# A change to a kernel

A Trainium2 kernel in Tile. Each change is traced through the code before it is run; then its result is given, and at the end why.

## The reference

~~~python
import jax, jax.numpy as jnp
from jax import lax
import numpy as np
D_MODEL = 1024
BATCH = 1
SEQ = 512
DEPTH = 1
CHUNK = 64
DN_HEADS = 8
DN_HEAD_DIM = 128
DN_WIDTH = DN_HEADS * DN_HEAD_DIM
DN_CONV = 4
CM_WIDTH = D_MODEL
CM_KERNEL = 31
N_BRANCH = 2
FFN_HIDDEN = -(-8 * D_MODEL // (3 * 256)) * 256
EPS = 1e-6
SPLITS = (DN_WIDTH, 2 * DN_WIDTH, 3 * DN_WIDTH, 4 * DN_WIDTH,
          4 * DN_WIDTH + DN_HEADS, 4 * DN_WIDTH + 2 * DN_HEADS,
          4 * DN_WIDTH + 2 * DN_HEADS + 2 * CM_WIDTH)
IN_COLS = 4 * DN_WIDTH + 2 * DN_HEADS + 2 * CM_WIDTH + N_BRANCH * D_MODEL
kernel_name = "hybrid_gdn_conformer_gated_block"
def rmsnorm(x, w):
    x32 = x.astype(jnp.float32)
    y = x32 * lax.rsqrt(jnp.mean(x32 * x32, axis=-1, keepdims=True) + EPS)
    return y.astype(x.dtype) * w
def layernorm(x, w, b):
    x32 = x.astype(jnp.float32)
    mu = jnp.mean(x32, axis=-1, keepdims=True)
    xc = x32 - mu
    y = xc * lax.rsqrt(jnp.mean(xc * xc, axis=-1, keepdims=True) + EPS)
    return y.astype(x.dtype) * w + b
def l2norm(x):
    return x * lax.rsqrt(jnp.sum(x * x, axis=-1, keepdims=True) + EPS)
def causal_depthwise_conv(x, w):
    K = w.shape[0]
    return lax.conv_general_dilated(
        x, w[:, None, :], window_strides=(1,), padding=[(K - 1, 0)],
        dimension_numbers=("NWC", "WIO", "NWC"), feature_group_count=x.shape[-1])
def gated_delta_rule_chunked(q, k, v, g, beta):
    q, k, v, g, beta = (t.astype(jnp.float32) for t in (q, k, v, g, beta))
    B, T, H, DK = q.shape
    DV = v.shape[-1]
    N = T // CHUNK
    chunk = lambda t: jnp.moveaxis(t.reshape(B, N, CHUNK, H, *t.shape[3:]), 3, 2)
    q = chunk(q) * (DK ** -0.5)
    k, v, g, beta = chunk(k), chunk(v), chunk(g), chunk(beta)
    gc = jnp.cumsum(g, axis=-1)
    idx = jnp.arange(CHUNK)
    tril = idx[:, None] >= idx[None, :]
    strict = idx[:, None] > idx[None, :]
    decay = jnp.exp(jnp.where(tril, gc[..., :, None] - gc[..., None, :], -jnp.inf))
    kk = jnp.einsum("bnhid,bnhjd->bnhij", k, k)
    m_low = jnp.where(strict, beta[..., :, None] * kk * decay, 0.0)
    t_mat = m_low + jnp.eye(CHUNK, dtype=jnp.float32)
    rhs = jnp.concatenate([v * beta[..., None], k * (beta * jnp.exp(gc))[..., None]], axis=-1)
    sol = lax.linalg.triangular_solve(t_mat, rhs, left_side=True, lower=True, unit_diagonal=True)
    u, w = sol[..., :DV], sol[..., DV:]
    attn = jnp.einsum("bnhid,bnhjd->bnhij", q, k) * decay
    q_dec = q * jnp.exp(gc)[..., None]
    g_last = gc[..., -1]
    k_dec = k * jnp.exp(g_last[..., None] - gc)[..., None]
    xs = tuple(jnp.moveaxis(t, 1, 0) for t in (u, w, attn, q_dec, k_dec, jnp.exp(g_last)))
    def step(S, xs_c):
        u_c, w_c, a_c, qd_c, kd_c, el_c = xs_c
        v_new = u_c - jnp.einsum("bhcd,bhde->bhce", w_c, S)
        o_c = jnp.einsum("bhcd,bhde->bhce", qd_c, S) + jnp.einsum("bhij,bhje->bhie", a_c, v_new)
        S = S * el_c[..., None, None] + jnp.einsum("bhcd,bhce->bhde", kd_c, v_new)
        return S, o_c
    S0 = jnp.zeros((B, H, DK, DV), jnp.float32)
    _, o = lax.scan(step, S0, xs)
    o = jnp.moveaxis(o, 0, 1)
    return jnp.moveaxis(o, 2, 3).reshape(B, T, H, DV)
def setup_inputs(seed: int = 0) -> dict:
    key = jax.random.key(seed)
    ks = jax.random.split(key, 24)
    L = DEPTH
    nrm = lambda k, shape, fan_in: jax.random.normal(k, shape, jnp.float32) * (fan_in ** -0.5)
    gain = lambda k, shape: 1.0 + 0.02 * jax.random.normal(k, shape, jnp.float32)
    small = lambda k, shape: 0.01 * jax.random.normal(k, shape, jnp.float32)
    dt = jnp.exp(jax.random.uniform(ks[7], (L, DN_HEADS), jnp.float32, np.log(1e-3), np.log(1e-1)))
    return {
        "x": jax.random.normal(ks[0], (BATCH, SEQ, D_MODEL), jnp.float32),
        "norm1_w": gain(ks[1], (L, D_MODEL)),
        "w_in": nrm(ks[2], (L, D_MODEL, IN_COLS), D_MODEL),
        "b_glu": small(ks[3], (L, 2 * CM_WIDTH)),
        "b_gates": small(ks[4], (L, N_BRANCH * D_MODEL)),
        "dn_conv_w": nrm(ks[5], (L, DN_CONV, 3 * DN_WIDTH), DN_CONV),
        "dn_A_log": jnp.log(jax.random.uniform(ks[6], (L, DN_HEADS), jnp.float32, 1.0, 16.0)),
        "dn_dt_bias": dt + jnp.log(-jnp.expm1(-dt)),
        "dn_norm_w": gain(ks[8], (L, DN_HEAD_DIM)),
        "dn_w_o": nrm(ks[9], (L, DN_WIDTH, D_MODEL), DN_WIDTH),
        "cm_dw_w": nrm(ks[10], (L, CM_KERNEL, CM_WIDTH), CM_KERNEL),
        "cm_dw_b": small(ks[11], (L, CM_WIDTH)),
        "cm_ln_w": gain(ks[12], (L, CM_WIDTH)),
        "cm_ln_b": small(ks[13], (L, CM_WIDTH)),
        "cm_w_pw2": nrm(ks[14], (L, CM_WIDTH, D_MODEL), CM_WIDTH),
        "cm_b_pw2": small(ks[15], (L, D_MODEL)),
        "w_out": nrm(ks[16], (L, D_MODEL, D_MODEL), D_MODEL),
        "norm2_w": gain(ks[17], (L, D_MODEL)),
        "ffn_w_gate_up": nrm(ks[18], (L, D_MODEL, 2 * FFN_HIDDEN), D_MODEL),
        "ffn_w_down": nrm(ks[19], (L, FFN_HIDDEN, D_MODEL), FFN_HIDDEN),
        "norm_f_w": gain(ks[20], (D_MODEL,)),
    }
def reference(x, norm1_w, w_in, b_glu, b_gates, dn_conv_w, dn_A_log, dn_dt_bias, dn_norm_w,
              dn_w_o, cm_dw_w, cm_dw_b, cm_ln_w, cm_ln_b, cm_w_pw2, cm_b_pw2, w_out,
              norm2_w, ffn_w_gate_up, ffn_w_down, norm_f_w):
    B, T, _ = x.shape
    for l in range(DEPTH):
        h = rmsnorm(x, norm1_w[l])
        proj = h @ w_in[l]
        q, k, v, z, b_raw, a_raw, glu, gates = jnp.split(proj, SPLITS, axis=-1)
        qkv = jax.nn.silu(causal_depthwise_conv(jnp.concatenate([q, k, v], axis=-1), dn_conv_w[l]))
        q, k, v = (t.reshape(B, T, DN_HEADS, DN_HEAD_DIM) for t in jnp.split(qkv, 3, axis=-1))
        q, k = l2norm(q.astype(jnp.float32)), l2norm(k.astype(jnp.float32))
        beta = jax.nn.sigmoid(b_raw.astype(jnp.float32))
        g = -jnp.exp(dn_A_log[l].astype(jnp.float32)) * jax.nn.softplus(
            a_raw.astype(jnp.float32) + dn_dt_bias[l].astype(jnp.float32))
        o = gated_delta_rule_chunked(q, k, v, g, beta).astype(x.dtype)
        o = rmsnorm(o, dn_norm_w[l]) * jax.nn.silu(z.reshape(B, T, DN_HEADS, DN_HEAD_DIM))
        out_a = o.reshape(B, T, DN_WIDTH) @ dn_w_o[l]
        ga, gb = jnp.split(glu + b_glu[l], 2, axis=-1)
        c = ga * jax.nn.sigmoid(gb)
        c = causal_depthwise_conv(c, cm_dw_w[l]) + cm_dw_b[l]
        c = jax.nn.silu(layernorm(c, cm_ln_w[l], cm_ln_b[l]))
        out_b = c @ cm_w_pw2[l] + cm_b_pw2[l]
        gate_a, gate_b = jnp.split(jax.nn.sigmoid(gates + b_gates[l]), 2, axis=-1)
        x = x + (gate_a * out_a + gate_b * out_b) @ w_out[l]
        h2 = rmsnorm(x, norm2_w[l])
        f_gate, f_up = jnp.split(h2 @ ffn_w_gate_up[l], 2, axis=-1)
        x = x + (jax.nn.silu(f_gate) * f_up) @ ffn_w_down[l]
    return rmsnorm(x, norm_f_w)
_drawn_inputs = setup_inputs
def setup_inputs(seed=0):
    import zlib
    import numpy as np
    out = dict(_drawn_inputs(seed))
    spreads = {}
    factors = {'norm1_w': 3.893,
     'b_glu': 62.169,
     'b_gates': 23.287,
     'dn_norm_w': 33.151,
     'cm_dw_b': 44.884,
     'cm_ln_w': 57.648,
     'cm_ln_b': 200.0,
     'cm_b_pw2': 185.964,
     'norm2_w': 12.751,
     'norm_f_w': 25.656}
    for name, (base, spread) in spreads.items():
        noise = np.random.default_rng([zlib.crc32(name.encode()), seed]).standard_normal(out[name].shape)
        drawn = base * np.exp(spread * noise) if base else spread * noise
        out[name] = __import__('jax').numpy.asarray(drawn.astype(out[name].dtype))
    for name, factor in factors.items():
        out[name] = (out[name] * factor).astype(out[name].dtype)
    return out
~~~

## The kernel

This version passes the check below. Parts that the changes do not touch are left out, as marked.

~~~python
from contextlib import ExitStack, contextmanager, nullcontext
import concourse.bass as bass
from concourse import mybir
from concourse._compat import with_exitstack
F32 = mybir.dt.float32
F32R = mybir.dt.float32r
I32 = mybir.dt.int32
AF = mybir.ActivationFunctionType
ALU = mybir.AluOpType
PSUM = bass.MemoryType.PSUM
DRAM = bass.MemoryType.DRAM
P = 128
T = 512
NT = 4
D = 1024
KD = 8
H = 8
FF = 22
OFF = 1600
PAD = 416
PAD3 = 368
START = 84
ROUND = 40
EPS = 1e-6
@with_exitstack
def block_kernel(ctx, tc, a):
    nc = tc.nc
    V, S, G, PE = nc.vector, nc.scalar, nc.gpsimd, nc.tensor
    small = ctx.enter_context(tc.tile_pool(name="small", bufs=1))
    wp = ctx.enter_context(tc.tile_pool(name="wp", bufs=3))
    pas = ctx.enter_context(ExitStack())
    pa_ = pas.enter_context(tc.tile_pool(name="pA", bufs=1))
    keep = ctx.enter_context(ExitStack())
    kp = keep.enter_context(tc.tile_pool(name="keep", bufs=1))
    base = ctx.enter_context(tc.tile_pool(name="base", bufs=1, side="right"))
    hps = ctx.enter_context(ExitStack())
    hp = hps.enter_context(tc.tile_pool(name="hp", bufs=1, side="right"))
    dram = ctx.enter_context(tc.tile_pool(name="scr", bufs=2, space=DRAM))
    base.tile([P, PAD3], F32, name="pad")
    cst = base.tile([P, 7 * P + 18], F32, name="cst")
# ... lines 41 to 43 left out
    vec = small.tile([P, 90], F32, name="vec")
# ... lines 45 to 47 left out
    rowp = small.tile([P, 2, H], F32, name="rowp")
    c4w = small.tile([P, 24, 4], F32, name="c4w")
    c31w = small.tile([P, KD, 31], F32, name="c31w")
    half = small.tile([P, 1], F32, name="half")
    V.memset(half, -0.5)
    half4 = small.tile([P, NT], F32, name="half4")
    V.memset(half4, -0.5)
    root4 = base.tile([P, NT], F32, name="root4")
    V.memset(root4, 0.5)
    one = small.tile([P, 1], F32, name="one")
    V.memset(one, 1.0)
    epsc = base.tile([P, 1], F32, name="epsc")
    V.memset(epsc, EPS)
    hh = hp.tile([P, KD, T], F32R, name="hh")
    hl = hp.tile([P, KD, T], F32R, name="hl")
    hhk, hlk = ([t[:, k, :] for k in range(KD)] for t in (hh, hl))
    mark = {}
    def marked(b, kind="drain"):
        mark[b.ins.engine, kind] = b.ins
        return b
    @contextmanager
    def behind(only=None):
        with ExitStack() as st:
            for i in list(mark.values()):
                if only is None or i.engine == only:
                    st.enter_context(tc.issue_after(i))
            yield
    loads = []
    def unit(ap, pool=None):
        aps = ap if isinstance(ap, tuple) else (ap,)
        n = T * len(aps) if isinstance(ap, tuple) else 1024
        raw, hi, lo = ((pool or wp).tile([P, n if pool else 1024], t, name=x)[:, 0:n]
                       for t, x in ((F32, "raw"), (F32R, "whi"), (F32R, "wlo")))
        for i, p in enumerate(aps):
            loads.append(nc.sync.dma_start(raw[:, i * T:(i + 1) * T] if len(aps) > 1 else raw, p))
        marked(S.activation(hi, raw, AF.Copy), "unit")
        marked(V.tensor_tensor(out=lo, in0=raw, in1=hi.bitcast(F32), op=ALU.subtract), "unit")
        return hi, lo
    def split3(ps, wt, xh, xl, first, last, mv=False):
        wh, wl = wt
        terms = ((wh, xh), (wh, xl), (wl, xh))
        for i, (w, m) in enumerate(terms):
            l, r = (m, w) if mv else (w, m)
            marked(PE.matmul(ps, l, r, start=first and i == 0, stop=last and i == 2))
    def col_tile(ps, ap, xh, xl):
        hi, lo = unit(ap)
        for k in range(KD):
            s = slice(k * P, (k + 1) * P)
            split3(ps, (hi[:, s], lo[:, s]), xh[k], xl[k], k == 0, k == KD - 1)
    psm = ctx.enter_context(tc.tile_pool(name="psm", bufs=3, space=PSUM))
    wbt, bat, swt, mrt = (kp.tile([P, T], F32, name="cv", bufs=KD) for _ in range(4))
    wbs = kp.tile([P, T], F32R, name="cv", bufs=KD)
    cv = [kp.tile([P, T], F32, name="cv", bufs=KD) for _ in range(KD)]
    tp = keep.enter_context(tc.tile_pool(name="tp", bufs=2))
    ph1 = ctx.enter_context(ExitStack())
    psg = ph1.enter_context(tc.tile_pool(name="psg", bufs=2, space=PSUM))
    psb = ph1.enter_context(tc.tile_pool(name="psb", bufs=1, space=PSUM))
    pst = ph1.enter_context(tc.tile_pool(name="pst", bufs=1, space=PSUM))
    psc = ph1.enter_context(tc.tile_pool(name="psc", bufs=1, space=PSUM))
    cs = []
    FK, F0 = FF // 2, 2
    sums = {n: dram.tile([FF - F0, P, T], F32, name=n, bufs=1) for n in ("s1", "s2", "s3", "s4")}
    gu = {n: a["wgu"][r * FF + F0:(r + 1) * FF][:, :, c * T:(c + 1) * T]
          for n, r, c in (("A11", 0, 0), ("A12", 0, 1), ("A21", 1, 0), ("A22", 1, 1))}
    def begin(n, m, i):
        with tc.issue_after(loads[-1].ins):
            nc.sync.dma_start(sums[n][2 * i:2 * i + 2], gu[m][2 * i:2 * i + 2])
    def plus(n, m, i, behind_):
        with tc.issue_after(behind_.ins):
            nc.gpsimd.dma_start(sums[n][5 * i:5 * i + 5], gu[m][5 * i:5 * i + 5] if m in gu else sums[m][5 * i:5 * i + 5],
                                accum_op=ALU.add, max_dma_last_dim=2048)
    mrow = dram.tile([H, NT, P], F32, name="mrow", bufs=1)
    with tc.tile_pool(name="st", bufs=2) as st:
        st.tile([P, PAD], F32, name="pad", bufs=1)
        uh = st.tile([P, KD, T], F32R, name="uh", bufs=1)
        ul = st.tile([P, KD, T], F32R, name="ul", bufs=1)
        xt = st.tile([P, KD, T], F32, name="xt", bufs=1)
        wb = wbt[:, 0:P].rearrange("p (k c) -> p k c", k=KD)
        early = [[p.tile([P, 1024], dt, name=n, **kw) for dt, n in ((F32, "raw"), (F32R, "whi"), (F32R, "wlo"))]
                 for p, kw in ((wp, {}), (wp, {}), (st, {}), (st, {}))]
        nc.sync.dma_start(vec, a["vec"])
        nc.scalar.dma_start(ident, a["cst"][:, 0:P])
        def load(u, q):
            s = slice(256 * q, 256 * q + 256)
            nc.sync.dma_start(early[u][0][:, s], a["win"][(40, 32, 41, 33)[u]][:, s])
        for q in range(4):
            nc.sync.dma_start(xt[:, 2 * q, :], a["xt"][2 * q])
            load(0, q)
            nc.sync.dma_start(xt[:, 2 * q + 1, :], a["xt"][2 * q + 1])
            if q == 0:
                nc.sync.dma_start(wb, a["wba"])
            for u in (1, 2):
                load(u, q)
        xtok = pa_.tile([P, NT, D], F32, name="A")
# ... lines 142 to 155 left out
        bps = psg.tile([P, T], F32, name="g")
        eps_ = [p.tile([P, T], F32, name=n) for p, n in ((psm, "mm"), (psm, "mm"), (psm, "mm"), (psb, "b"))]
# ... lines 158 to 172 left out
        ss = st.tile([P, 2, NT], F32, name="rms_ss", bufs=1)
# ... lines 174 to 176 left out
        G.tensor_tensor(out=ss[:, 1], in0=ss[:, 0], in1=half4, op=ALU.pow)
        ps = psg.tile([P, 4, P], F32, name="g")
        for n in range(NT):
            PE.matmul(ps[:, n, :], ss[:, 1, n:n + 1].broadcast_to([P, P]), ident, start=True, stop=True)
        rsb = st.tile([P, T], F32, name="rsb", bufs=1)
# ... lines 182 to 188 left out
        def glu0(i):
            sg = tp.tile([P, T], F32, name="sg")
            V.tensor_tensor(out=sg, in0=eps_[2 * i], in1=rsb, op=ALU.mult)
            S.activation(sg, sg, AF.Sigmoid, bias=b_glu[:, 8 + i:9 + i])
            c = tp.tile([P, T + 30], F32, name="c", bufs=3)
            V.memset(c[:, 0:30], 0.0)
            V.tensor_tensor(out=c[:, 30:], in0=eps_[2 * i + 1], in1=rsb, op=ALU.mult)
            V.scalar_tensor_tensor(out=c[:, 30:], in0=c[:, 30:], scalar=b_glu[:, i:i + 1], in1=sg,
                                   op0=ALU.add, op1=ALU.mult)
            cs.append(c)
# ... lines 199 to 208 left out
        bap = psg.tile([P, 4, P], F32, name="g")
# ... lines 210 to 215 left out
        sm = base.tile([P, 7, NT, H], F32, name="sm")
# ... lines 217 to 239 left out
    gp = ph1.enter_context(tc.tile_pool(name="gp", bufs=1))
    Y = gp.tile([P, NT, P], F32, name="Y")
    Q1 = gp.tile([P, NT, 64], F32, name="Q1")
    Q2 = gp.tile([P, NT, 64], F32, name="Q2")
    X = gp.tile([P, NT, 64], F32, name="X")
    Xd = gp.tile([P, NT, 64], F32, name="Xd")
    Yd = gp.tile([P, NT, 32], F32, name="Yd")
    Yl = gp.tile([P, NT, 64], F32, name="Yl")
    Ye = gp.tile([P, NT, P], F32, name="Ye")
    for t in (X, Y, Q1, Q2, Xd, Yd, Yl, Ye):
        G.memset(t, 0.0)
    def proj(j):
        ps = psm.tile([P, T], F32, name="mm")
        hi, lo = unit(a["win"][j])
        for k in range(KD):
            s = slice(k * P, (k + 1) * P)
            if k:
                yield
            split3(ps, (hi[:, s], lo[:, s]), hh[:, k, :], hl[:, k, :], k == 0, k == KD - 1)
        return ps
    def conv4(j, name):
        ps = yield from proj(j)
        acc = tp.tile([P, T], F32, name="acc4")
        S.activation(acc, ps, AF.Copy, scale=c4w[:, j, 3:4])
        for k in (2, 1, 0):
            s = 3 - k
            marked(V.scalar_tensor_tensor(out=acc[:, s:], in0=ps[:, :T - s], scalar=c4w[:, j, k:k + 1],
                                          in1=acc[:, s:], op0=ALU.mult, op1=ALU.add))
        o = gp.tile([P, NT, P], F32, name=name, bufs=1 if name == "vT" else 3)
        marked(S.activation(o.rearrange("p n t -> p (n t)"), acc, AF.Silu))
        yield
        return o
    zall = pa_.tile([P, H, T], F32, name="A")
    junk = tp.tile([P, T], F32, name="pa", bufs=1)
    def tok(src, pool, tag):
        ps = pool.tile([P, 4, P], F32, name=tag)
        for n in range(NT):
            PE.transpose(ps[:, n, :], src[:, n, :], ident)
        return ps
    def decay(h):
        DT = gp.tile([P, NT, P], F32, name="DT", bufs=2)
        nc.sync.dma_start(DT.rearrange("p n t -> p (n t)"),
                          mrow[h].rearrange("n t -> (n t)").partition_broadcast(P))
        G.tensor_tensor(out=DT, in0=DT, in1=neg.rearrange("p (a t) -> p a t", a=1).broadcast_to([P, NT, P]),
                        op=ALU.add)
        for n in range(NT):
            S.activation(DT[:, n, :], DT[:, n, :], AF.Exp, bias=nmc[:, n, h:h + 1])
        return DT
    def front(h, kT, DT):
        sq = junk[:, 0:P]
        ss = gp.tile([P, 8, NT], F32, name="ss", bufs=5)
# ... lines 291 to 293 left out
        kd = gp.tile([P, 3, P], F32, name="kd", bufs=3)
        for n in range(3):
            S.activation(kd[:, n, :], ps[:, n, :], AF.Copy, scale=kdf[:, n, h:h + 1])
        kk, rk, nk, nb2, b2 = ss[:, 3], ss[:, 4], ss[:, 5], ss[:, 6], ss[:, 7]
        V.tensor_scalar(out=kk, in0=ss[:, 0], scalar1=EPS, scalar2=None, op0=ALU.add)
        V.reciprocal(out=rk, in_=kk)
        G.tensor_tensor(out=nk, in0=kk, in1=root4, op=ALU.pow)
        V.tensor_tensor(out=nb2, in0=rk, in1=nbeta[:, :, h], op=ALU.mult)
        V.tensor_tensor(out=b2, in0=rk, in1=beta[:, :, h], op=ALU.mult)
        ps = psg.tile([P, 4, P], F32, name="g")
        for n in range(NT):
            PE.matmul(ps[:, n, :], kT[:, n, :], kT[:, n, :], start=True, stop=True)
        Un = gp.tile([P, NT, P], F32, name="Un", bufs=3)
        for n in range(NT):
            S.activation(Un[:, n, :], ps[:, n, :], AF.Copy, scale=nb2[:, n:n + 1])
        G.tensor_tensor(out=Un, in0=Un, in1=DT, op=ALU.mult)
        cp = gp.tile([P, NT, 32], F32, name="cp")
# ... lines 311 to 313 left out
        cc = gp.tile([P, NT, 16], F32, name="cc")
        S.activation(cc, cp[:, :, 0:16], AF.Copy, scale=mh1)
        V.scalar_tensor_tensor(out=cc, in0=cp[:, :, 16:32], scalar=mh2, in1=cc, op0=ALU.mult, op1=ALU.add)
        sc = dram.tile([8, 16, NT, 16], F32, name="sc")
        nc.sync.dma_start(sc.rearrange("b k n c -> (b k) n c"), cc)
        U = gp.tile([P, 16, NT, 16], F32, name="U", bufs=2)
# ... lines 320 to 322 left out
        Ud = gp.tile([P, NT, P], F32, name="Ud", bufs=3)
        G.tensor_tensor(out=Ud, in0=Un, in1=mc.rearrange("p (a t) -> p a t", a=1).broadcast_to([P, NT, P]),
                        op=ALU.mult)
        y = gp.tile([P, NT, 16], F32, name="y", bufs=3)
        S.copy(out=y, in_=idc.rearrange("p (a c) -> p a c", a=1).broadcast_to([P, NT, 16]))
        for k in range(15):
            w = 15 - k
            tm = gp.tile([P, NT, 16], F32, name="ytm")
# ... lines 331 to 334 left out
    def front2(kT, qT, vT, DT, ss):
        nk = ss[:, 5]
        ps = tok(vT, psg, "g")
        Vp = gp.tile([P, NT, P], F32, name="Vp", bufs=3)
        for n in range(NT):
            S.activation(Vp[:, n, :], ps[:, n, :], AF.Copy, scale=nk[:, n:n + 1])
        ps = psg.tile([P, 4, P], F32, name="g")
        for n in range(NT):
            PE.matmul(ps[:, n, :], kT[:, n, :], qT[:, n, :], start=True, stop=True)
        at = gp.tile([P, NT, P], F32, name="at", bufs=3)
        V.tensor_tensor(out=at, in0=ps, in1=DT, op=ALU.mult)
        qq = tp.tile([P, NT, P], F32, name="acc4")
        S.activation(qq, qT, AF.Square)
        ps = psg.tile([P, 4, P], F32, name="g")
# ... lines 349 to 352 left out
    def chain(h, kT, qT, ss, kd, b2, Un, Ud, Vp, at, yq, zs):
        sq = junk[:, 0:P]
        y = gp.tile([P, NT, 32], F32, name="yb")
        xc = gp.tile([P, NT, 32], F32, name="xc")
# ... lines 357 to 364 left out
        ps = psb.tile([P, 4, P], F32, name="b")
        for n in range(NT):
            PE.matmul(ps[:, n, 0:16], Ud[:, n, :], xc[:, n, 0:16], start=True, stop=True)
        Q0 = gp.tile([P, NT, 16], F32, name="Q0")
        S.activation(Q0, ps[:, :, 0:16], AF.Copy)
        yield 2
        ps = psb.tile([P, 4, P], F32, name="b")
# ... lines 372 to 385 left out
        ps = psb.tile([P, 4, P], F32, name="b")
# ... lines 387 to 394 left out
        ps = psb.tile([P, 4, P], F32, name="b")
# ... lines 396 to 405 left out
        ps = psb.tile([P, 4, P], F32, name="b")
# ... lines 407 to 410 left out
        ps = psb.tile([P, 4, P], F32, name="b")
# ... lines 412 to 415 left out
        o = gp.tile([P, NT, P], F32, name="o", bufs=3)
        Sp = None
        for n in range(NT):
            ps = pst.tile([P, 4, P], F32, name="st")
            if n == 0:
                R = Vp[:, 0, :]
            else:
                PE.matmul(ps[:, 0, :], kT[:, n, :], Sp, start=True, stop=True)
                PE.matmul(ps[:, 2, :], qT[:, n, :], Sp, start=True, stop=True)
                R = gp.tile([P, P], F32, name="R", bufs=3)
# ... lines 426 to 429 left out
            w = gp.tile([P, P], F32, name="w", bufs=2)
# ... lines 431 to 435 left out
            if n < NT - 1:
                Sn = gp.tile([P, P], F32, name="S", bufs=2)
# ... lines 438 to 444 left out
            else:
                Ae = gp.tile([P, P], F32, name="R", bufs=3)
# ... lines 447 to 455 left out
        tc.keep_in_program_order(G.tensor_tensor(out=ss[:, 4], in0=ss[:, 3], in1=half4, op=ALU.pow))
        ended.append([count[0], False, (h, o, ss, zs)])
    def scaled(h, o, ss, zs):
        with behind():
            for n in range(NT):
                S.activation(o[:, n, :], o[:, n, :], AF.Copy, scale=ss[:, 4, n:n + 1])
    def finish(h, o, ss, zs):
        with behind():
            ps = tok(o, psb, "b")
            V.scalar_tensor_tensor(out=zs, in0=ps.rearrange("p n t -> p (n t)"), scalar=dnw,
                                   in1=zs, op0=ALU.mult, op1=ALU.mult)
    def glu(i):
        pb = yield from proj(40 + i)
        sg = tp.tile([P, T], F32, name="sg")
        marked(S.activation(sg, pb, AF.Sigmoid, bias=b_glu[:, 8 + i:9 + i]))
        yield
        pa = yield from proj(32 + i)
        c = tp.tile([P, T + 30], F32, name="c", bufs=3)
        V.memset(c[:, 0:30], 0.0)
        marked(V.scalar_tensor_tensor(out=c[:, 30:], in0=pa, scalar=b_glu[:, i:i + 1], in1=sg,
                                      op0=ALU.add, op1=ALU.mult))
        cs.append(c)
        yield
    sacc = tp.tile([P, T], F32, name="sacc", bufs=1)
    def conv31(i, c):
        acc = psc.tile([P, T], F32, name="cps")
        S.activation(acc, c[:, 0:T], AF.Identity, scale=c31w[:, i, 0:1], bias=dw_b[:, i:i + 1])
        for k in range(1, 31):
            V.scalar_tensor_tensor(out=acc, in0=c[:, k:k + T], scalar=c31w[:, i, k:k + 1], in1=acc,
                                   op0=ALU.mult, op1=ALU.add)
        S.activation(cv[i], acc, AF.Copy)
        if i == 1:
            V.tensor_tensor(out=sacc, in0=cv[0], in1=cv[1], op=ALU.add)
        elif i > 1:
            V.tensor_tensor(out=sacc, in0=sacc, in1=cv[i], op=ALU.add)
    sgd = [dram.tile([P, T], F32, name="sgd", bufs=16) for _ in range(16)]
    def gate(i):
        ps = yield from proj(48 + i)
        sg = tp.tile([P, T], F32, name="sg")
        marked(S.activation(sg, ps, AF.Sigmoid, bias=b_gate[:, i:i + 1]))
        nc.sync.dma_start(sgd[i], sg)
        yield
    def ln_mean():
        ps = psm.tile([P, T], F32, name="mm")
        PE.matmul(ps, ones, sacc, start=True, stop=True)
        mu = tp.tile([P, T], F32, name="pa", bufs=1)
        S.activation(mu, ps, AF.Copy, scale=1.0 / D)
        vacc = tp.tile([P, T], F32, name="sacc", bufs=1)
        for i in range(KD):
# ... lines 505 to 507 left out
            else:
                sq2 = tp.tile([P, T], F32, name="acc4")
# ... lines 510 to 512 left out
    def ln_norm(vacc):
        ps = psm.tile([P, T], F32, name="mm")
        PE.matmul(ps, ones, vacc, start=True, stop=True)
        rstd = tp.tile([P, T], F32, name="pa", bufs=1)
        S.activation(rstd, ps, AF.Sqrt, scale=1.0 / D, bias=epsc)
        V.reciprocal(out=rstd, in_=rstd)
        for i in range(KD):
            V.tensor_tensor(out=cv[i], in0=cv[i], in1=rstd, op=ALU.mult)
            S.activation(cv[i], cv[i], AF.Silu, scale=ln_w[:, i:i + 1], bias=ln_b[:, i:i + 1])
    queue = []
    def step():
        while queue:
            try:
                next(queue[0])
            except StopIteration:
                queue.pop(0)
                continue
            count[0] += 1
            if count[0] % ROUND == 0:
                background()
            return True
        return False
    def close():
        if ended and count[0] - ended[0][0] > ROUND - 8:
            if ended[0][1]:
                finish(*ended.pop(0)[2])
            else:
                scaled(*ended[0][2])
                ended[0][1] = True
    def gates(a, b):
        for i in range(a, b):
            close()
            yield from gate(i)
    def background():
        prio = tc.cur_priority
        tc.cur_priority = prio + OFF
        while len(convs) < len(cs):
            conv31(len(convs), cs[len(convs)])
            convs.append(1)
        tc.cur_priority = prio
    def decays():
        yield 2
        gps = psg.tile([P, 4, P], F32, name="g")
        fl = lambda t: t.rearrange("p n h -> p (n h)")
        for i, m in enumerate((tri, suf, ones, mid)):
            PE.matmul(gps[:, i, 0:32], m, fl(g), start=True, stop=True)
        S.activation(fl(egc), gps[:, 0, 0:32], AF.Exp)
        S.activation(fl(kdf), gps[:, 1, 0:32], AF.Exp)
        S.activation(fl(egl), gps[:, 2, 0:32], AF.Exp)
        V.tensor_scalar(out=negc, in0=egc, scalar1=-1.0, scalar2=None, op0=ALU.mult)
        V.tensor_scalar(out=fl(nmc), in0=gps[:, 3, 0:32], scalar1=-1.0, scalar2=None, op0=ALU.mult)
        mps = psg.tile([P, 4, P], F32, name="g")
        PE.matmul(mps[0:32, 0, :], fl(g), mid, start=True, stop=True)
        mr = mrt[0:32, 0:P]
        S.activation(mr, mps[0:32, 0, :], AF.Copy)
        for n in range(NT):
            nc.sync.dma_start(mrow[:, n, :], mr[n * H:(n + 1) * H])
        dts.append(decay(0))
    def head(h, done):
# ... lines 572 to 576 left out
        for _ in range(2):
            next(v)
            yield
        DT = dts.pop(0)
# ... lines 581 to 588 left out
        def second():
            Vp, at = front2(k_, q_, v_, DT, ss)
            done.append((h, k_, q_, ss, kd, b2, Un, Ud, Vp, at, y, z_))
            yield 0
        chains.append([count[0] + 5, second()])
        yield
    def others():
        for i in range(2, KD):
            yield from glu(i)
        yield from gates(0, 16)
    def take(n):
        for _ in range(n):
            if next(rest, 0) == 0:
                return
            yield
    last = [None]
    done, ended, dts, convs, count, chains = [], [], [], [], [0], [[0, decays()]]
    rest = others()
    for h in range(H):
        queue.append(head(h, done))
        queue.append(take(8))
    queue.append(rest)
    nh = 0
    plan = [(60 + 80 * j + 8 * i, begin, n, m, i) for j, (n, m) in
            enumerate((("s1", "A21"), ("s3", "A11"), ("s2", "A11"), ("s4", "A12"))) for i in range(10)]
    plan += [(at + 20 * i, plus, n, m, i) for at, n, m in
             ((160, "s1", "A22"), (240, "s3", "A21"), (320, "s2", "s1"), (410, "s4", "s2")) for i in range(4)]
    plan.sort(key=lambda p: p[0])
    while step() or chains:
        while plan and plan[0][0] <= count[0]:
            _, f, *w = plan.pop(0)
            f(*w, *([last[0]] if f is plus else []))
        if nh < H and count[0] >= START + ROUND * nh:
            chains.append([0, chain(*done[nh])])
            nh += 1
        for c in list(chains):
            if c[0] <= count[0] or not queue:
                with behind():
                    n = next(c[1], None)
                if n is None:
                    chains.remove(c)
                else:
                    c[0] = count[0] + n
    background()
    for _, sc, e in ended:
        if not sc:
            scaled(*e)
        finish(*e)
    ph1.close()
    psw = ctx.enter_context(tc.tile_pool(name="psw", bufs=5, space=PSUM))
    ph2 = ctx.enter_context(ExitStack())
    mp = ph2.enter_context(tc.tile_pool(name="mp", bufs=2))
    mp.tile([P, PAD], F32, name="pad", bufs=1)
    def gate_of(i):
        sg = mp.tile([P, T], F32, name="gsl", bufs=2)
        nc.sync.dma_start(sg, sgd[i])
        return sg
    def split(src):
        hi = mp.tile([P, T], F32R, name="yh", bufs=KD)
        lo = mp.tile([P, T], F32R, name="yl", bufs=KD)
        S.activation(hi, src, AF.Copy)
        V.tensor_tensor(out=lo, in0=src, in1=hi.bitcast(F32), op=ALU.subtract)
        return hi, lo
    mas = []
    oh, ol = zip(*[split(zall[:, k, :]) for k in range(KD)])
    for j in range(KD):
# ... lines 655 to 658 left out
        ps = psm.tile([P, T], F32, name="mm")
        col_tile(ps, a["wo"][j], oh, ol)
        ma = mp.tile([P, T], F32, name="ma", bufs=KD + 1)
# ... lines 662 to 664 left out
    nw2 = mp.tile([P, D], F32, name="nw2", bufs=1)
    nc.gpsimd.dma_start(nw2, a["n2w"].partition_broadcast(P))
    mh, ml = [], []
    y1 = pa_.tile([P, NT, D], F32, name="A")
    for n in range(NT):
        nc.sync.dma_start(y1[:, n, :], a["x"][n])
    for j in range(KD):
        ps = psm.tile([P, T], F32, name="mm")
        col_tile(ps, a["wpw"][j], yh, yl)
        mb = tp.tile([P, T], F32, name="acc4")
        V.scalar_tensor_tensor(out=mb, in0=ps, scalar=b_pw2[:, j:j + 1], in1=gate_of(8 + j), op0=ALU.add, op1=ALU.mult)
        V.tensor_tensor(out=mb, in0=mb, in1=mas[j], op=ALU.add)
        mh.append(mp.tile([P, T], F32R, name="ma", bufs=KD + 1))
        ml.append(kp.tile([P, T], F32R, name="cv", bufs=KD))
        S.activation(mh[j], mb, AF.Copy)
        V.tensor_tensor(out=ml[j], in0=mb, in1=mh[j].bitcast(F32), op=ALU.subtract)
    ysp = [dram.tile([P, D], F32, name="ysp", bufs=NT) for _ in range(NT)]
    def tok_mm(wname, kts, xh, xl, post, between):
        for hf in range(2):
            acc = [psw.tile([P, T], F32, name="w") for _ in range(NT)]
            nu, tail = kts // 2, 3 if hf == 1 else 0
            def part(n, kp2, w):
                hi, lo = w
                ts = slice(n * P, (n + 1) * P)
                for kk in range(2):
                    k = 2 * kp2 + kk
                    s = slice(kk * 512, kk * 512 + 512)
                    split3(acc[n], (hi[:, s], lo[:, s]), xh[k][:, ts], xl[k][:, ts], k == 0, k == kts - 1, mv=True)
# ... lines 693 to 698 left out
            for n in range(NT):
# ... lines 700 to 704 left out
                post(hf, n, cs)
    def rms_half(ss, hf, n, cs, sq, last, y1=y1):
        S.activation(sq, y1[:, n, cs], AF.Square, scale=1.0 / 32, accum_out=ss[:, hf, n:n + 1])
        t = ss[:, 2, n:n + 1]
        G.tensor_scalar(out=t, in0=ss[:, hf, n:n + 1], scalar1=t if hf else EPS, scalar2=None, op0=ALU.add)
        if last:
            G.tensor_tensor(out=ss[:, 3, n:n + 1], in0=t, in1=half, op=ALU.pow)
    ss2 = mp.tile([P, 4, NT], F32, name="ss2", bufs=1)
    xs2 = mp.tile([P, NT, D], F32, name="xs2", bufs=1)
    def norm2(hf, n, cs):
        rms_half(ss2, hf, n, cs, tp.tile([P, T], F32, name="sg"), hf)
        if hf:
# ... lines 717 to 720 left out
            if n == NT - 1:
                transposes(2)
                for f in (0, FF):
                    first.append((psw.tile([P, T], F32, name="w"), unit(a["wgu"][f])))
# ... lines 725 to 727 left out
    def transposes(n):
        ts = slice(n * P, (n + 1) * P)
        for j in range(2):
            ps = psm.tile([P, 4, P], F32, name="mm")
            with behind(mybir.EngineType.PE):
                for c in range(4):
                    k = 4 * j + c
                    PE.transpose(ps[:, c, :], xs2[:, n, k * P:(k + 1) * P], ident)
            k4 = slice(4 * j, 4 * j + 4)
            S.activation(hh[:, k4, ts], ps, AF.Copy)
            V.tensor_tensor(out=hl[:, k4, ts], in0=ps, in1=hh[:, k4, ts].bitcast(F32), op=ALU.subtract)
    first = []
    def k_loop(ps, w, ts):
        for k in range(KD):
            s = slice(k * P, (k + 1) * P)
            split3(ps[:, ts], (w[0][:, s], w[1][:, s]), hh[:, k, ts], hl[:, k, ts], k == 0, k == KD - 1)
    tok_mm("wout", KD, mh, ml, norm2, transposes)
    ph2.close()
    keep.close()
    pas.close()
    TH, KH = T // 2, KD // 2
    t1, t2 = slice(0, TH), slice(TH, T)
    fp = ctx.enter_context(tc.tile_pool(name="fp", bufs=FF))
    fxs = ctx.enter_context(ExitStack())
    fx = fxs.enter_context(tc.tile_pool(name="fx", bufs=1))
    fqs = ctx.enter_context(ExitStack())
    fq = fqs.enter_context(tc.tile_pool(name="fq", bufs=1, side="right"))
    fms, set1 = [], []
    def xsplit(hi, lo, src):
        S.activation(hi, src, AF.Copy)
        V.tensor_tensor(out=lo, in0=src, in1=hi.bitcast(F32), op=ALU.subtract)
    def tt(out, in0, in1, op, eng=V):
        return eng.tensor_tensor(out=out, in0=in0, in1=in1, op=op)
    def xset():
        return tuple(ff.tile([P, T], F32R, name=n, bufs=FK) for n in ("fh", "fl"))
    def hidden():
        fms.append(fp.tile([P, T], F32, name="fm"))
        return fms[-1]
    def operands(f):
        if f < FK:
            set1.append(xset())
            hi, lo = (t[:, t1] for t in set1[f])
            xsplit(hi, lo, fms[f][:, t1])
            return
        b, fm = fms[f - FK], fms[f]
        s1 = fq.tile([P, TH], F32, name="s1")
        tt(s1, b[:, t2], fm[:, t2], ALU.subtract)
        hi, lo = (t[:, t2] for t in set1[f - FK])
        xsplit(hi, lo, s1)
        tt(b[:, t2], b[:, t1], b[:, t2], ALU.subtract, G)
        last[0] = tt(b[:, t1], s1, b[:, t1], ALU.subtract, G)
    for f in range(F0):
        if f:
            pg, pu = (psm.tile([P, T], F32, name="mm") for _ in range(2))
            col_tile(pg, a["wgu"][f], hhk, hlk)
        else:
            pg, pu = first[0][0], first[1][0]
            k_loop(*first[0], slice(2 * P, T))
        sg = fq.tile([P, T], F32, name="cw", bufs=2)
        S.activation(sg, pg, AF.Silu)
        if f:
            col_tile(pu, a["wgu"][FF + f], hhk, hlk)
        else:
            k_loop(*first[1], slice(2 * P, T))
        tt(hidden(), pu, sg, ALU.mult)
    kl, kh = slice(0, KH), slice(KH, KD)
    xb = []
    for i, (ks, ts, eng) in enumerate(((kl, t1, V), (kl, t2, V), (kh, t2, V), (kh, t1, G))):
        xb.append(fx.tile([P, KH, TH], F32, name="xb%d" % i))
        tt(xb[i], hh[:, ks, ts].bitcast(F32), hl[:, ks, ts].bitcast(F32), ALU.add, eng)
    b11, b12, b22, b21 = xb
    tt(b11, b11, b12, ALU.subtract)
    tt(b12, b22, b12, ALU.subtract, G)
    tt(b22, b22, b11, ALU.add)
    tt(b21, b22, b21, ALU.subtract)
    T2, T3, T4 = ([fq.tile([P, KH, TH], F32R, name="%s%d" % (n, i)) for n in ("th", "tl")] for i in range(3))
    xsplit(*T4, b21)
    S.activation(T2[0], b22, AF.Copy, scale=-1.0)
    V.scalar_tensor_tensor(out=T2[1], in0=b22, scalar=-1.0, in1=T2[0].bitcast(F32), op0=ALU.mult, op1=ALU.subtract)
    xsplit(*T3, b12)
    B11, B21, B22 = ([t[:, ks, ts] for t in (hh, hl)] for ks, ts in ((kl, t1), (kh, t1), (kh, t2)))
    T1 = [t[:, kl, t2] for t in (hh, hl)]
    def hprod(ps, w, i, x):
        for k in range(KH):
            c = slice(i * T + k * P, i * T + k * P + P)
            split3(ps, (w[0][:, c], w[1][:, c]), x[0][:, k, :], x[1][:, k, :], k == 0, k == KH - 1)
    bank = lambda: psw.tile([P, T], F32, name="w")
    bank2 = lambda: psm.tile([P, T], F32, name="mm")
    def pair(f):
        z = [bank() for _ in range(4)] if f % 2 == 0 else [bank(), bank2(), bank2(), bank2()]
        s = lambda n: sums[n][f - F0]
        w = unit(a["wgu"][f])
        w46 = unit((a["wgu"][FF + f][:, T:], s("s2")))
        hprod(z[0][:, t1], w, 0, B11)
        hprod(z[1][:, t1], w, 1, B21)
        hprod(z[2][:, t1], w46, 0, T4)
        w37 = unit((s("s4"), s("s3")))
        hprod(z[0][:, t2], w46, 1, T2)
        cw = fq.tile([P, T], F32, name="cw", bufs=2)
        S.copy(out=cw[:, t1], in_=z[0][:, t1])
        u = fq.tile([P, TH], F32, name="cu")
        tt(u, cw[:, t1], z[0][:, t2], ALU.add)
        hprod(z[1][:, t2], w37, 0, B22)
        w5 = unit((s("s1"),))
        hprod(z[3][:, t1], w37, 1, T3)
        v = fq.tile([P, TH], F32, name="cv2")
        tt(v, u, z[3][:, t1], ALU.add)
        if f == F0:
            xsplit(*T1, b11)
        hprod(z[2][:, t2], w5, 0, T1)
        tt(cw[:, t2], u, z[2][:, t2], ALU.add)
        fm = hidden()
        tt(fm.rearrange("p (i t) -> p i t", i=2), z[2].rearrange("p (i t) -> p i t", i=2),
           v.rearrange("p (a t) -> p a t", a=1).broadcast_to([P, 2, TH]), ALU.add)
        tt(cw, cw, z[1], ALU.add)
        S.activation(cw, cw, AF.Silu)
        V.scalar_tensor_tensor(out=fm, in0=fm, scalar=-1.0, in1=cw, op0=ALU.mult, op1=ALU.mult)
    wsum = [dram.tile([P, 4, T], F32, name="wsum", bufs=FK) for _ in range(FK)]
    def dsums(k):
        r = fs.tile([P, 4, T], F32, name="wst")
        nc.gpsimd.dma_start(r, a["wdn"][k].rearrange("p (i c) -> p i c", i=4))
        b11, b12, b21, b22 = (r[:, i, :] for i in range(4))
        tt(b22, b12, b22, ALU.add, G)
        tt(b12, b11, b12, ALU.add, G)
        tt(b11, b22, b11, ALU.add, G)
        tt(b21, b11, b21, ALU.add, G)
        nc.gpsimd.dma_start(wsum[k], r)
    ff, nk = None, 0
    for f in range(F0, FF):
        pair(f)
        if ff is None:
            fxs.close()
            ff = ctx.enter_context(tc.tile_pool(name="ff", bufs=FK))
            fss = ctx.enter_context(ExitStack())
            fs = fss.enter_context(tc.tile_pool(name="fs", bufs=1))
            for i in range(F0):
                operands(i)
        operands(f)
        while nk < FK and f >= F0 + 5 * nk // 3:
            dsums(nk)
            nk += 1
    fss.close()
    fqs.close()
    hps.close()
    dp = ctx.enter_context(tc.tile_pool(name="dp", bufs=2, side="right"))
    nfw = dp.tile([P, D], F32, name="nfw", bufs=1)
    nc.gpsimd.dma_start(nfw, a["nfw"].partition_broadcast(P))
    y2 = dp.tile([P, NT, D], F32, name="y2", bufs=1)
    ss3 = dp.tile([P, 5, NT], F32, name="ss3", bufs=1)
    o0 = [dp.tile([P, T], F32, name="o0", bufs=2) for _ in range(2)]
    c1, c2 = slice(0, T), slice(T, D)
    def squares(hf, n, cs, last=False):
        rms_half(ss3, hf, n, cs, dp.tile([P, T], F32, name="rms_sq", bufs=1)[:, 0:cs.stop - cs.start], last, y2)
    def scaled_out(n, cs, eng):
        o = dp.tile([P, T], F32, name="o1")
        V.scalar_tensor_tensor(out=o, in0=y2[:, n, cs], scalar=ss3[:, 3, n:n + 1], in1=nfw[:, cs],
                               op0=ALU.mult, op1=ALU.mult)
        eng.dma_start(a["out"][n][:, cs], o)
    def first_half(n):
        squares(0, n, c1)
        G.tensor_tensor(out=o0[n], in0=y2[:, n, c1], in1=nfw[:, c1], op=ALU.mult)
    def out(n):
        S.activation(o0[n], o0[n], AF.Copy, scale=ss3[:, 3, n:n + 1])
        nc.scalar.dma_start(a["out"][n][:, c1], o0[n])
        scaled_out(n, c2, nc.sync)
    def add(n, cs, what, op=ALU.add, eng=V):
        tt(y2[:, n, cs], y2[:, n, cs], what, op, eng)
    def prods(w, i, x, j, accs, first, last):
        ws, xs = slice(i * T, i * T + T), [slice(j * TH + n * P, j * TH + n * P + P) for n in range(2)]
        for acc, ts in zip(accs, xs):
            split3(acc, (w[0][:, ws], w[1][:, ws]), x[0][:, ts], x[1][:, ts], first, last, mv=True)
# ... lines 899 to 911 left out
    def set_2(k):
        set2.append(xset())
        xsplit(*set2[k], fms[k])
    def set_3(k):
        set3.append(xset())
        xsplit(*set3[k], fms[FK + k])
        tt(fms[k][:, t1], fms[FK + k][:, t1], fms[k][:, t1], ALU.add, G)
    def set_4(k):
        if k % 2 == 0:
            set4.append(xset())
        hi, lo = (t[:, k % 2 * TH:k % 2 * TH + TH] for t in set4[k // 2])
        xsplit(hi, lo, fms[k][:, t1])
# ... lines 924 to 928 left out
    u = [dp.tile([P, T], F32, name="u") for _ in range(2)]
# ... lines 930 to 933 left out
        add(n, c1, u[n], eng=G)
    p6, p7 = [bank(), bank2()], [bank2(), bank2()]
    two(lambda k: (wt(k, 2), wt(k, 3)), set2, p6 + p7, set_3)
    for n in range(2):
        tt(u[n], u[n], p6[n], ALU.add)
        add(n, c2, u[n], ALU.subtract, G)
        v = dp.tile([P, T], F32, name="v")
# ... lines 941 to 947 left out
    for k2 in range((FK + 1) // 2):
        ws.append(unit(tuple(wd(k, 3) for k in range(2 * k2, min(2 * k2 + 2, FK)))))
    def part(k, n, ps, c, cw, first, last):
        w, x, j = ws[k // 2], set4[k // 2], k % 2
        cs, ts = slice(j * T + c, j * T + c + cw), slice(j * TH + n * P, j * TH + n * P + P)
        split3(ps, (w[0][:, cs], w[1][:, cs]), x[0][:, ts], x[1][:, ts], first, last, mv=True)
# ... lines 954 to 1016 left out
def kernel(**inputs):
# ... lines 1018 to 1024 left out
    for name, v in _layout(inputs).items():
        arrays[f"in_{name}_dram"] = v
        aps[name] = nc.dram_tensor(f"in_{name}_dram", v.shape, _mybir.dt.from_np(v.dtype), kind="ExternalInput").ap()
    aps["out"] = nc.dram_tensor("out_0_dram", (NT, P, D), _mybir.dt.float32, kind="ExternalOutput").ap()
# ... lines 1029 to 1033 left out
~~~

## The check

Each version is built for the chip and then run in the instruction-level simulator with its race detector on. The run must end, and the outputs must be finite and agree with the reference within bounds. A version can fail by a data race, a semaphore race, a deadlock, NaN or inf, wrong values, a read of memory that it has not written, or a refusal by the build. The simulator fills memory that was never written with NaN and refuses most reads of bytes that still belong to an earlier tile. Tile gives a tile its slot at its first write; tiles of one tag take their slots in the order in which the code first writes them, while other ready work may be reordered; a deadlock over slots is found when the kernel is built.

## Change 1, to the kernel above

~~~diff
--- before.py
+++ after.py
@@ -72,7 +72,8 @@
                 if only is None or i.engine == only:
                     st.enter_context(tc.issue_after(i))
             yield
-    loads = []
+    loads, start_feed = [], [False]
+    last = [None]
     def unit(ap, pool=None):
         aps = ap if isinstance(ap, tuple) else (ap,)
         n = T * len(aps) if isinstance(ap, tuple) else 1024
@@ -80,6 +81,8 @@
                        for t, x in ((F32, "raw"), (F32R, "whi"), (F32R, "wlo")))
         for i, p in enumerate(aps):
             loads.append(nc.sync.dma_start(raw[:, i * T:(i + 1) * T] if len(aps) > 1 else raw, p))
+        if start_feed[0] and feed:
+            feed_one(last[0])
         marked(S.activation(hi, raw, AF.Copy), "unit")
         marked(V.tensor_tensor(out=lo, in0=raw, in1=hi.bitcast(F32), op=ALU.subtract), "unit")
         return hi, lo
@@ -105,17 +108,20 @@
     pst = ph1.enter_context(tc.tile_pool(name="pst", bufs=1, space=PSUM))
     psc = ph1.enter_context(tc.tile_pool(name="psc", bufs=1, space=PSUM))
     cs = []
-    FK, F0 = FF // 2, 2
+    FK, F0 = FF // 2, 6
     sums = {n: dram.tile([FF - F0, P, T], F32, name=n, bufs=1) for n in ("s1", "s2", "s3", "s4")}
     gu = {n: a["wgu"][r * FF + F0:(r + 1) * FF][:, :, c * T:(c + 1) * T]
           for n, r, c in (("A11", 0, 0), ("A12", 0, 1), ("A21", 1, 0), ("A22", 1, 1))}
-    def begin(n, m, i):
+    feed = [("s1", 0)] + [w for p in range(FF - F0) for w in (("s3", p), ("s2", p), ("s1", p + 1), ("s4", p))]
+    feed = [(*w, *{"s1": ("A21", gu["A22"]), "s3": ("A11", gu["A21"]), "s2": ("A11", sums["s1"]),
+                   "s4": ("A12", sums["s2"])}[w[0]]) for w in feed if w[1] < FF - F0]
+    fed = []
+    def feed_one(behind_):
+        n, p, m, other = feed.pop(0)
         with tc.issue_after(loads[-1].ins):
-            nc.sync.dma_start(sums[n][2 * i:2 * i + 2], gu[m][2 * i:2 * i + 2])
-    def plus(n, m, i, behind_):
-        with tc.issue_after(behind_.ins):
-            nc.gpsimd.dma_start(sums[n][5 * i:5 * i + 5], gu[m][5 * i:5 * i + 5] if m in gu else sums[m][5 * i:5 * i + 5],
-                                accum_op=ALU.add, max_dma_last_dim=2048)
+            nc.sync.dma_start(sums[n][p], gu[m][p])
+        with tc.issue_after((fed[-1] if fed else behind_).ins):
+            fed.append(nc.gpsimd.dma_start(sums[n][p], other[p], accum_op=ALU.add, max_dma_last_dim=2048))
     mrow = dram.tile([H, NT, P], F32, name="mrow", bufs=1)
     with tc.tile_pool(name="st", bufs=2) as st:
         st.tile([P, PAD], F32, name="pad", bufs=1)
@@ -601,7 +607,6 @@
             if next(rest, 0) == 0:
                 return
             yield
-    last = [None]
     done, ended, dts, convs, count, chains = [], [], [], [], [0], [[0, decays()]]
     rest = others()
     for h in range(H):
@@ -609,15 +614,8 @@
         queue.append(take(8))
     queue.append(rest)
     nh = 0
-    plan = [(60 + 80 * j + 8 * i, begin, n, m, i) for j, (n, m) in
-            enumerate((("s1", "A21"), ("s3", "A11"), ("s2", "A11"), ("s4", "A12"))) for i in range(10)]
-    plan += [(at + 20 * i, plus, n, m, i) for at, n, m in
-             ((160, "s1", "A22"), (240, "s3", "A21"), (320, "s2", "s1"), (410, "s4", "s2")) for i in range(4)]
-    plan.sort(key=lambda p: p[0])
     while step() or chains:
-        while plan and plan[0][0] <= count[0]:
-            _, f, *w = plan.pop(0)
-            f(*w, *([last[0]] if f is plus else []))
+        start_feed[0] = count[0] >= 340
         if nh < H and count[0] >= START + ROUND * nh:
             chains.append([0, chain(*done[nh])])
             nh += 1
@@ -748,11 +746,12 @@
     TH, KH = T // 2, KD // 2
     t1, t2 = slice(0, TH), slice(TH, T)
     fp = ctx.enter_context(tc.tile_pool(name="fp", bufs=FF))
+    fs = ctx.enter_context(tc.tile_pool(name="fs", bufs=1))
     fxs = ctx.enter_context(ExitStack())
     fx = fxs.enter_context(tc.tile_pool(name="fx", bufs=1))
     fqs = ctx.enter_context(ExitStack())
     fq = fqs.enter_context(tc.tile_pool(name="fq", bufs=1, side="right"))
-    fms, set1 = [], []
+    fms, set1 = [], [None] * FK
     def xsplit(hi, lo, src):
         S.activation(hi, src, AF.Copy)
         V.tensor_tensor(out=lo, in0=src, in1=hi.bitcast(F32), op=ALU.subtract)
@@ -765,7 +764,7 @@
         return fms[-1]
     def operands(f):
         if f < FK:
-            set1.append(xset())
+            set1[f] = xset()
             hi, lo = (t[:, t1] for t in set1[f])
             xsplit(hi, lo, fms[f][:, t1])
             return
@@ -776,7 +775,19 @@
         xsplit(hi, lo, s1)
         tt(b[:, t2], b[:, t1], b[:, t2], ALU.subtract, G)
         last[0] = tt(b[:, t1], s1, b[:, t1], ALU.subtract, G)
+    wsum = [dram.tile([P, 4, T], F32, name="wsum", bufs=FK) for _ in range(FK)]
+    def dsums(k):
+        r = fs.tile([P, 4, T], F32, name="wst")
+        nc.gpsimd.dma_start(r, a["wdn"][k].rearrange("p (i c) -> p i c", i=4))
+        b11, b12, b21, b22 = (r[:, i, :] for i in range(4))
+        tt(b22, b12, b22, ALU.add, G)
+        tt(b12, b11, b12, ALU.add, G)
+        tt(b11, b22, b11, ALU.add, G)
+        tt(b21, b11, b21, ALU.add, G)
+        nc.gpsimd.dma_start(wsum[k], r)
     for f in range(F0):
+        if f % 2:
+            dsums(f // 2)
         if f:
             pg, pu = (psm.tile([P, T], F32, name="mm") for _ in range(2))
             col_tile(pg, a["wgu"][f], hhk, hlk)
@@ -797,7 +808,7 @@
         tt(xb[i], hh[:, ks, ts].bitcast(F32), hl[:, ks, ts].bitcast(F32), ALU.add, eng)
     b11, b12, b22, b21 = xb
     tt(b11, b11, b12, ALU.subtract)
-    tt(b12, b22, b12, ALU.subtract, G)
+    last[0] = tt(b12, b22, b12, ALU.subtract, G)
     tt(b22, b22, b11, ALU.add)
     tt(b21, b22, b21, ALU.subtract)
     T2, T3, T4 = ([fq.tile([P, KH, TH], F32R, name="%s%d" % (n, i)) for n in ("th", "tl")] for i in range(3))
@@ -842,31 +853,18 @@
         tt(cw, cw, z[1], ALU.add)
         S.activation(cw, cw, AF.Silu)
         V.scalar_tensor_tensor(out=fm, in0=fm, scalar=-1.0, in1=cw, op0=ALU.mult, op1=ALU.mult)
-    wsum = [dram.tile([P, 4, T], F32, name="wsum", bufs=FK) for _ in range(FK)]
-    def dsums(k):
-        r = fs.tile([P, 4, T], F32, name="wst")
-        nc.gpsimd.dma_start(r, a["wdn"][k].rearrange("p (i c) -> p i c", i=4))
-        b11, b12, b21, b22 = (r[:, i, :] for i in range(4))
-        tt(b22, b12, b22, ALU.add, G)
-        tt(b12, b11, b12, ALU.add, G)
-        tt(b11, b22, b11, ALU.add, G)
-        tt(b21, b11, b21, ALU.add, G)
-        nc.gpsimd.dma_start(wsum[k], r)
-    ff, nk = None, 0
+    fxd = False
     for f in range(F0, FF):
         pair(f)
-        if ff is None:
+        if not fxd:
             fxs.close()
             ff = ctx.enter_context(tc.tile_pool(name="ff", bufs=FK))
-            fss = ctx.enter_context(ExitStack())
-            fs = fss.enter_context(tc.tile_pool(name="fs", bufs=1))
-            for i in range(F0):
-                operands(i)
+            fxd = True
+        if f % 2 and f // 2 < FK:
+            dsums(f // 2)
+        if f < 2 * F0:
+            operands(f - F0)
         operands(f)
-        while nk < FK and f >= F0 + 5 * nk // 3:
-            dsums(nk)
-            nk += 1
-    fss.close()
     fqs.close()
     hps.close()
     dp = ctx.enter_context(tc.tile_pool(name="dp", bufs=2, side="right"))
~~~

### Trace

1. Hunks in order.
   - `loads`/`start_feed` and `last` are defined before `unit`.
   - `unit` calls `feed_one(last[0])` between its loads and its split.
   - `F0` goes from 2 to 6, so `sums` tiles become [16, P, T] and the `gu` slices start at row 6. `begin`/`plus` become `feed`/`feed_one`, one slice at a time.
   - `plan` and the old `last` go; `start_feed[0] = count[0] >= 340` comes in.
   - Pool `fs` opens before `fx` and lives to the end. `set1` becomes an indexed list.
   - `wsum`/`dsums` move up, with `dsums(f // 2)` on odd f in the F0 loop.
   - `last[0]` also takes the `b12` op.
   - The pair loop interleaves `operands(f - F0)` and `operands(f)`; `fss.close()` goes.

2. Names. `unit` reads `feed`, bound later in the enclosing function. Units traced earlier would stop at `start_feed[0]` being False, so the name is not looked up. Inside the comprehension `gu` and `sums` exist. Is `last[0]` still None at the first feed? Its phase-1 assignment is in unprinted lines. The previous version used `behind_.ins` at count 160 with the same list, so it was set by then, and 340 is later. From the second feed on, `fed[-1]` is used.

3. Feed list. Entries are s1[0], then for p = 0..15: s3[p], s2[p], s1[p+1], s4[p]. The filter drops s1[16], leaving 64 entries.
   - p=0: s1[0] = A21+A22, s3[0] = A11+A21, s2[0] = A11+s1[0], s1[1], s4[0] = A12+s2[0].
   - p=7: s1[7] was fed in trip 6, ahead of s2[7].
   - p=15: s3, s2, s4, with s1[15] fed in trip 14.

   The sums equal the old `plus` table, and each source is traced before its use.

4. Shapes. `gu["A22"]` is `wgu[28:44]`, columns 512:1024, 16 slices of [P, 512]. `gu["A11"]` is `wgu[6:22]`, columns 0:512. `sums[n][p]` is [P, 512] and matches. The reader is `sums[n][f - F0]`, f = 6..21, index 0..15, in range. The accumulating DMA is issued from gpsimd, which the Trainium skill's DMA page requires, with float32 on both sides, so no cast.

5. Does each slice get written, in traced order, before `pair` reads it? An unfed slice would be NaN.
   - The flag is True in the last phase-1 trips: the old plan's last item sat at count 470, and 60 projections at about 8 counts each put the end near 480 or more. It is never reset afterwards.
   - At 8 or so counts per projection, 340 to about 480 gives at least about 16 units.
   - Then `wo` 8, `wpw` 8, `first` 2 and the F0 loop 5×2 = 10, besides those of `tok_mm` (partly left out).
   - That is at least 44 fed before the first pair.
   - Pair p needs entries through index 4p+4 and each pair's four units feed four more. p=0 needs 5, has 44; p=7 needs 33, and by then all 64 are in; p=15 needs 64 at most, all in.

   Even with no phase-1 feeding, 28 would be ahead of the first pair. No unwritten read.

6. Ordering of the DRAM bytes. Three parties touch `sums[n][p]`: the sync copy, the gpsimd accumulate, and the sync load in `unit`. An accumulate reads its destination and writes it later with nothing holding the bytes, and DMAs on one queue are not ordered by completion; the Trainium skill's DMA page says so. The order must come from completion semaphores. All three name the same tile, and Tile records read-after-write and write-after-write on tile accesses and emits the waits. The `issue_after` edges are only extra. The source read in `other[p]` for s2 and s4 is also a tile slice. No race follows.

7. Can the queues lock? The sync copy goes behind `loads[-1]`, which waits for a `raw` slot freed by earlier splits. The gpsimd accumulate waits for that copy and goes behind `fed[-1]`. Every edge points from an earlier traced instruction to a later one, and `sums` tags have bufs=1 with one tile each, so no slot is contested. This unit's own split does not depend on its feed. No cycle.

8. `dsums` trips. F0 loop: f=1,3,5 give k=0,1,2. Pair loop: f=7,9,...,21 give k=3..10. All 11 `wsum` tiles are written once, before the later half reads them. `wst` has bufs=1; the next load waits for the store out of it. The gpsimd adds are on SBUF, legal.

9. f=6: `operands(0)`, `operands(6)`; f=7: 1, 7; f=10: 4, 10; f=11: `operands(5)`, then `operands(11)`, which writes the t2 half of `set1[0]` and rewrites `fms[0]`. `fms[0][:, t1]` was split at f=6. f=16 uses `set1[5]`, filled at f=11; f=21 uses `set1[10]`. Entries 0..10 are all filled before their t2 halves. `ff` exists by then, since it is entered before the first `operands`.

10. Would the write order 0,6,1,7,... hurt `fh`/`fl` slots for `set2`? Eleven tiles fill 11 slots. If `set2[1]` had to wait for `set1[6]`, the products on `set1[2..6]` do not need `set2`, and other ready work may pass. The driver `two` is partly left out; no printed line closes a cycle.

11. Space. At pair time the pools are the same as before: wp 36 KiB, fp 44, ff 44, fs 8, hp 32, fq 31, base about 6.3, small about 2, total about 203.3 KiB against 208. In bytes: wp 36864, fp 45056, ff 45056, fs 8192, hp 32768, fq 31744 make 199680. Base has pad 1472, cst 3656, sm 896 and crumbs, about 6.2 KB; small about 2.2 KB. That is some 208,100 of about 212,800, and the composition at this point is unchanged. The F0 phase has fx 16 KiB instead of ff 44, which is less. In the last phase fs adds 8 KiB, while hp and fq release 63 KiB and printed `dp` tags take about 38 KiB; the rest is unseen. `fxs.close()` still closes the top left pool, as fs lies beneath it.

12. PSUM. The F0 loop takes two `mm` banks per f from 3, each freed by its Silu or multiply; f=2 waits, no more. F0 stays even, so the bank split in `pair` begins as before. `hh[:, kl, t2]` is overwritten only at f == F0, after all `col_tile` uses and the `xb` reads.

13. Weighing: no fault found. The riskiest access is the load of `s("s2")` and `s("s1")` right after their accumulates, closed by the traced order in step 5 and by tile tracking on `sums[n][p]`. Residual risk is in the unseen part of the `dp` phase and in slot order through `two`. The forecast is that it passes.

Verdict before the run: it passes the check (chance of passing: 81 in 100).

### Result

The version passed the check.

## Why change 1 passed

A near version produced NaN or inf:

~~~text
NonfiniteError: wsum_6693 has 65536 nan elements, 100%
~~~

From that version to this one (the hunks that bear on the fault; 2 others are left out):

~~~diff
--- before.py
+++ after.py
@@ -775,5 +776,17 @@
         tt(b[:, t2], b[:, t1], b[:, t2], ALU.subtract, G)
         last[0] = tt(b[:, t1], s1, b[:, t1], ALU.subtract, G)
+    wsum = [dram.tile([P, 4, T], F32, name="wsum", bufs=FK) for _ in range(FK)]
+    def dsums(k):
+        r = fs.tile([P, 4, T], F32, name="wst")
+        nc.gpsimd.dma_start(r, a["wdn"][k].rearrange("p (i c) -> p i c", i=4))
+        b11, b12, b21, b22 = (r[:, i, :] for i in range(4))
+        tt(b22, b12, b22, ALU.add, G)
+        tt(b12, b11, b12, ALU.add, G)
+        tt(b11, b22, b11, ALU.add, G)
+        tt(b21, b11, b21, ALU.add, G)
+        nc.gpsimd.dma_start(wsum[k], r)
     for f in range(F0):
+        if f % 2:
+            dsums(f // 2)
         if f:
             pg, pu = (psm.tile([P, T], F32, name="mm") for _ in range(2))
@@ -841,30 +854,16 @@
         S.activation(cw, cw, AF.Silu)
         V.scalar_tensor_tensor(out=fm, in0=fm, scalar=-1.0, in1=cw, op0=ALU.mult, op1=ALU.mult)
-    wsum = [dram.tile([P, 4, T], F32, name="wsum", bufs=FK) for _ in range(FK)]
-    def dsums(k):
-        r = fs.tile([P, 4, T], F32, name="wst")
-        with tc.issue_after(last[0].ins):
-            nc.gpsimd.dma_start(r, a["wdn"][k].rearrange("p (i c) -> p i c", i=4))
-        b11, b12, b21, b22 = (r[:, i, :] for i in range(4))
-        tt(b22, b12, b22, ALU.add, G)
-        tt(b12, b11, b12, ALU.add, G)
-        tt(b11, b22, b11, ALU.add, G)
-        tt(b21, b11, b21, ALU.add, G)
-        nc.gpsimd.dma_start(wsum[k], r)
-    ff, nk = None, 0
+    fxd = False
     for f in range(F0, FF):
         pair(f)
-        if ff is None:
+        if not fxd:
             fxs.close()
             ff = ctx.enter_context(tc.tile_pool(name="ff", bufs=FK))
-            fss = ctx.enter_context(ExitStack())
-            fs = fss.enter_context(tc.tile_pool(name="fs", bufs=1))
-            for i in range(F0):
-                operands(i)
+            fxd = True
+        if f % 2 and f // 2 < FK:
+            dsums(f // 2)
+        if f < 2 * F0:
+            operands(f - F0)
         operands(f)
-        while nk < FK and f >= F0 + 5 * nk // 3:
-            dsums(nk)
-            nk += 1
-    fss.close()
     fqs.close()
     hps.close()
~~~

The place most open to breakage was the coverage of the 11 `wsum` tiles once `F0` became 6. Here `if f % 2: dsums(f // 2)` gives k = 0, 1, 2 for f = 1, 3, 5. In the pair loop `if f % 2 and f // 2 < FK` gives k = 3 to 10 for f = 7 to 21. All 11 tiles are written.

The printed hunks change no `F0` line, and the 2 left-out hunks are described as not bearing on the fault, so the near version also runs with 6. It kept `while nk < FK and f >= F0 + 5 * nk // 3`. For nk = 9 that asks f >= 21, the last trip. For nk = 10 it asks f >= 22, and f stops at 21, so `dsums(10)` is never called. The message reports 65536 NaN elements, 100%, which is 128 × 512: one of the four [P, T] blocks of a `wsum` tile. The message gives only the name `wsum_6693`; `wsum[10]` is the one `wsum` tile that gets no `dsums` call.

In the kernel before the change the same `while` was protected by `F0 = 2`: nk = 10 asked f >= 18.

The deciding rule is from the code: every tile read later needs its `dsums` call. That unwritten memory is NaN comes from the check's description.

On a chip. No chip run of this version is shown, and a pass in the simulator leaves that open.

The trace in hindsight. The forecast was right. Step 8 decided it: k = 0 to 2 and 3 to 10 recount to 11 tiles, each written once. It did not note that the removed `while` would have stopped at k = 9 with `F0` at 6.

Step 12 is false in "takes two `mm` banks per f": f = 0 takes none there, since `pg, pu = first[0][0], first[1][0]` come from `psw`.

Step 2 rested on left-out lines for the first value of `last[0]`. Step 10 left the slot order through `two` open, and step 11 left part of the `dp` space open. The pass settles these for the build and the simulator.

To carry over. When a change moves a loop's start that also paces a side job by a threshold, compute the threshold of the job's last item against the loop's last index and count the tiles written.
